# A change to a kernel

A Trainium2 kernel in raw Bass. Each change is traced through the code before it is run; then its result is given, and at the end why.

## The inputs

From the reference program:

~~~python
D_MODEL = 1024
BATCH = 1
SEQ = 512
DEPTH = 2
A_HEADS = 4
A_DK = 64
A_DV = 64
B_HEADS = 8
B_GROUPS = 2
B_HPG = B_HEADS // B_GROUPS
B_DH = 64
C_HEADS = 4
C_DH = 64
MIX_WIDTH = A_HEADS * A_DV + B_HEADS * B_DH + C_HEADS * C_DH
D_FF = 4 * D_MODEL
ROPE_THETA = 500000.0
ROT_DIM = B_DH // 4
EPS = 1e-6
NEG_BIG = -1e30
POS_BIG = 1e30
TINY = 1e-30
HGRN_CHUNK = 64
CMP_BLOCK = 32
CMP_STRIDE = 16
CMP_HIDDEN = 128
SEL_BLOCK = 64
SEL_TOPK = 16
WINDOW = 512
NSA_QBLOCK = 64
FOX_QBLOCK = 128
IN_SPLIT = (
    A_HEADS * A_DK, A_HEADS * A_DK, A_HEADS * A_DV, A_HEADS * A_DV,
    B_HEADS * B_DH,
    B_GROUPS * B_DH, B_GROUPS * B_DH,
    B_GROUPS * B_DH, B_GROUPS * B_DH,
    B_GROUPS * B_DH, B_GROUPS * B_DH,
    3 * B_HEADS,
    C_HEADS * C_DH, C_HEADS * C_DH, C_HEADS * C_DH, C_HEADS,
)
IN_WIDTH = sum(IN_SPLIT)
GRID_W = 64
Q_BLOCK = 128
A_HEAD_DIM = 64
A_ROT = A_HEAD_DIM // 4
A_Q = A_HEADS * 2 * A_HEAD_DIM
A_K = A_HEADS * 2 * A_HEAD_DIM
B_NOPE = 64
def setup_inputs(seed=0):
    out = dict(first_inputs(seed))
    for name, value in second_inputs(seed + 1).items():
        if name != "x":
            out[name + "_2"] = value
    return out
def setup_inputs(seed=0):
    import zlib
    import numpy as np
    out = dict(_drawn_inputs(seed))
    spreads = {}
    factors = {'hgrn_lb_logits': 2.873,
     'hgrn_onorm_g': 4.092,
     'nsa_qn_g': 8.0,
     'nsa_kn_g': 8.0,
     'nsa_cmp_pos': 5.445,
     'fox_qn_g': 5.579,
     'fox_kn_g': 6.067,
     'fox_fb': 27.41,
     'even_lam_q1_2': 7.242,
     'even_lam_k1_2': 8.0,
     'even_lam_q2_2': 8.0,
     'even_lam_k2_2': 6.391,
     'even_subln_g_2': 33.202,
     'even_q_norm_g_2': 8.0,
     'even_w_uq_2': 2.927,
     'even_kv_norm_g_2': 8.0,
     'odd_rel_bias_2': 43.86,
     'b_router_group_2': 6.918,
     'b_router_expert_2': 20.98}
    for name, (base, spread) in spreads.items():
        noise = np.random.default_rng([zlib.crc32(name.encode()), seed]).standard_normal(out[name].shape)
        drawn = base * np.exp(spread * noise) if base else spread * noise
        out[name] = jnp.asarray(drawn.astype(out[name].dtype))
    for name, factor in factors.items():
        out[name] = (out[name] * factor).astype(out[name].dtype)
    return out
~~~

## The kernel

This version passes the check below. Parts that the changes do not touch are left out, as marked.

~~~python
import math
from contextlib import ExitStack
import concourse.bass as bass
from concourse import mybir
F32 = mybir.dt.float32
F32R = mybir.dt.float32r
U32 = mybir.dt.uint32
ALU = mybir.AluOpType
ACT = mybir.ActivationFunctionType
AX = mybir.AxisListType
ADD, SUB, MUL, MAX, MIN = ALU.add, ALU.subtract, ALU.mult, ALU.max, ALU.min
NEG = -1e30
TINY = 1e-30
BOUND = 1e38
S, D = 512, 1024
# ... lines 16 to 29 left out
def constants():
# ... lines 31 to 43 left out
    for i in range(7):
        L = 1 << i
# ... lines 46 to 60 left out
    tok = 2 * (128 * np.arange(4)[None, :, None] + p[:, None, None]) + np.arange(2)[None, None, :]
# ... lines 62 to 76 left out
    def __init__(self, handle, step):
        self.h, self.step, self.n, self.at = handle, step, 0, {}
    def __call__(self, *key):
        self.n += self.step
        self.at[key] = self.n
        return self.h, self.step
class Sigs:
    def __init__(self, nc, ctx):
        self.nc, self.ctx, self.all = nc, ctx, {}
# ... lines 86 to 96 left out
    reciprocal = tensor_copy = memset = bn_stats = bn_aggr = max = max_index = tensor_single_scalar = _none
    tensor_tensor_reduce = dma_start = indirect_dma_start = copy_predicated = then_inc = _none
class Eng:
    def __init__(self, S, real):
        self.S, self.real, self.e, self.seen = S, real, Null(), {}
# ... lines 102 to 112 left out
    def wait_any(self, names, *key):
        if self.counting:
            return
        have = [n for n in names if key in self.S[n].at]
        assert have, (names, key)
        for n in have:
            self.wait_ge(n, *key)
    def then(self, name, inst, *key):
        key = key or ("step", self.S[name].n)
        inst.then_inc(*self.S[name](*key))
        self.wait_ge(name, *key)
    def wait_end(self, stage):
        if self.counting or stage is None:
            return
        for name, sig in self.S.all.items():
            if sig.step == 1 and sig.at["end", stage] > self.seen.get(name, 0):
                self.seen[name] = sig.at["end", stage]
                self.real.wait_ge(sig.h, self.seen[name])
def bc(ap, axis, n):
    a = ap.unsqueeze(axis)
    sh = list(a.shape)
    sh[axis] = n
    return a.broadcast_to(sh)
def lagged(n, *lags):
    for step in range(n + max(lags)):
        for ph, lag in enumerate(lags):
            if 0 <= step - lag < n:
                yield ph, step - lag
# ... lines 141 to 145 left out
class Kern:
    def __init__(self, nc, ctx, A, out, scr):
        self.nc, self.A, self.out, self.xd, self.yd, self.tab = nc, A, out, scr["xd"], scr["yd"], scr["tab"]
        self.total = 52900
        at = (nc.sbuf_base + 31) // 32 * 32
        ctx.enter_context(nc.sbuf_tensor("arena", [128, self.total], F32))
        self.mem = nc.alloc_sbuf_tensor_at("mem", [128, self.total], F32, offset=at)
        self.at, self.rounded = at, {}
        self.memu = ctx.enter_context(nc.sbuf_tensor("memu", [128, 160], U32))
        self.bank = [ctx.enter_context(nc.psum_tensor(f"ps{i}", [128, 512], F32)) for i in range(8)]
        self.osem = {n: ctx.enter_context(nc.semaphore("over_" + n)) for n in
                     ("idx", "w", "row", "gath", "turn", "xt", "up", "sig", "v", "down", "y", "out")}
        self.S = Sigs(nc, ctx)
        self.pe, self.dve, self.act = Eng(self.S, nc.tensor), Eng(self.S, nc.vector), Eng(self.S, nc.scalar)
        self.pool, self.sp = Eng(self.S, nc.gpsimd), Eng(self.S, nc.sync)
        self.top = self.pieces = 0
        self.layout()
    def m(self, off, n, parts=128, p0=0):
        assert off + n <= self.total, (off, n)
        return self.mem[p0:p0 + parts, off:off + n]
    def r(self, off, n):
        assert off + n <= self.total and n <= 4096, (off, n)
        if (off, n) not in self.rounded:
            self.rounded[off, n] = self.nc.alloc_sbuf_tensor_at(f"r{off}_{n}", [128, n], F32R,
                                                                offset=self.at + 4 * off)
        return self.rounded[off, n][:, :]
    def halves(self, off):
        return [self.r(off + 2048 * i, 2048).rearrange("p (k n) -> p k n", k=4) for i in range(2)]
    def block(self, off):
        hs = self.halves(off)
        return lambda kk: hs[kk // 4][:, kk % 4, :]
# ... lines 177 to 181 left out
    def layout(self):
        self.X = self.m(self.alloc(4096), 4096).rearrange("p (t n) -> p t n", t=4)
        self.HTo = self.alloc(4096)
        self.HT = self.m(self.HTo, 4096).rearrange("p (k n) -> p k n", k=8)
        self.slots = [self.alloc(4096) for _ in range(3)]
        self.spare = self.alloc(4096)
# ... lines 188 to 191 left out
        self.ident = const("ident")
# ... lines 193 to 205 left out
        A = self.A
# ... lines 207 to 227 left out
        self.L0 = self.top
# ... lines 229 to 233 left out
        self.chunks, self.where, self.before, self.freed = weight_chunks(self.A), {}, {}, {}
        held, order, at, even = {}, list(self.slots), 0, 0
# ... lines 236 to 265 left out
        sp = self.sp
# ... lines 267 to 286 left out
def dram_chunk(src, k, cols, parts=128):
    c0, n = cols
# ... lines 289 to 307 left out
        for half in range(2):
# ... lines 309 to 338 left out
    def __init__(self, K, name, prev):
        self.K, self.S, self.name, self.prev = K, K.S, name, prev.name if prev else None
        self.setup()
    def setup(self):
        pass
    def pe(self, pe):
        pass
    def act(self, act):
        pass
    def dve(self, dve):
        pass
    def pool(self, pool):
        pass
    def sp(self, sp):
        pass
# ... lines 354 to 356 left out
        K = self.K
# ... lines 358 to 365 left out
    def sp(self, sp):
        K, S = self.K, self.S
        for t in range(4):
            sp.e.dma_start(K.X[:, t, :], K.A["x"][0, 128 * t:128 * t + 128, :]).then_inc(*S["d_x"]("x"))
        for o, i in K.first_loads:
            sp.e.dma_start(o, i).then_inc(*S["d_c"]("c"))
        K.load_weights(-1)
    def pe(self, pe):
        pe.wait_ge("d_c", "c")
    def pool(self, pool):
        pool.wait_ge("d_c", "c")
    def act(self, act):
        K = self.K
# ... lines 379 to 384 left out
        K, S = self.K, self.S
# ... lines 386 to 407 left out
    def __init__(self, K, name, prev, lo, src=None, gain=None, scratch=0):
        self.lo, self.src, self.gain, self.scratch = lo, src, gain, scratch
        super().__init__(K, name, prev)
    def setup(self):
        K = self.K
# ... lines 413 to 417 left out
    def place(self, hs, u):
        return hs[u % 2][:, :, 128 * (u // 2):128 * (u // 2) + 128]
    def ps(self, u):
        return self.K.bank[4 + u % 4][:, :].rearrange("p (k n) -> p k n", k=4)
# ... lines 422 to 424 left out
        K, S = self.K, self.S
# ... lines 426 to 440 left out
        K, S = self.K, self.S
# ... lines 442 to 447 left out
                act.e.activation(self.place(self.hr, u), self.ps(u), ACT.Copy).then_inc(*S["nx_hi"](self.name, u))
# ... lines 449 to 471 left out
        K, S = self.K, self.S
# ... lines 473 to 480 left out
                                  self.ps(u)).then_inc(*S["nx_lo"](self.name, u))
# ... lines 482 to 506 left out
class Job:
    def __init__(self, mode, n, chunk, hi, lo, group, first=True, last=True, acts=None, dves=None):
        self.mode, self.n, self.chunk, self.hi, self.lo = mode, n, chunk, hi, lo
        self.group, self.first, self.last, self.acts, self.dves = group, first, last, acts, dves
# ... lines 511 to 513 left out
    def __init__(self, K, name, prev, jobs, entered=None):
        self.jobs, self.entered = jobs, entered or (prev.name if prev else None)
        super().__init__(K, name, prev)
    def setup(self):
        K = self.K
# ... lines 519 to 521 left out
        for i, (job, kk) in enumerate(self.plan):
# ... lines 523 to 525 left out
        K = self.K
        job, kk = self.plan[i]
# ... lines 528 to 533 left out
        S = self.S
        pe.wait_end(self.entered)
        for i, (job, kk) in enumerate(self.plan):
# ... lines 537 to 556 left out
        for i, (job, kk) in enumerate(self.plan):
# ... lines 558 to 565 left out
        job, kk = self.plan[i]
        w, wh, _ = self.piece(i)
# ... lines 568 to 575 left out
        for i, (job, kk) in enumerate(self.plan):
# ... lines 577 to 595 left out
    def sp(self, sp):
        K = self.K
        K.load_weights(K.names.index(self.jobs[-1].chunk))
def copies(dst, view=lambda ps: ps):
    def acts(act, st, job, j, ps):
        if j % 2 == 0:
            act.e.activation(dst(j), view(ps), ACT.Copy).then_inc(*st.S["dn_ev_a"](st.name, job.group, j))
    def dves(dve, st, job, j, ps):
        if j % 2:
            dve.e.tensor_copy(dst(j), view(ps)).then_inc(*st.S["dn_ev_v"](st.name, job.group, j))
    return {"acts": acts, "dves": dves}
def adds(K, n, alpha=None):
# ... lines 608 to 616 left out
    S, e = K.S, (act or dve).e
# ... lines 618 to 644 left out
        base = K.L0
# ... lines 646 to 649 left out
        self.V = self.PV[:, :, 540:1060].rearrange("p t (s d) -> p t s d", s=8)
# ... lines 651 to 664 left out
        self.SUM, self.mx = K.m(s + 48, 80), K.m(s + 128, 32).rearrange("p (t h) -> p t h", t=4)
# ... lines 666 to 672 left out
    def acts(act, st, job, j, ps):
        if j % 2 == 0:
            for c, n, dst, view in pieces:
                r = act.e.activation(dst(j), view(ps[:, c:c + n]), ACT.Copy)
            r.then_inc(*st.S["dn_ev_a"](st.name, job.group, j))
    def dves(dve, st, job, j, ps):
        if j % 2:
            for c, n, dst, view in pieces:
                r = dve.e.tensor_copy(dst(j), view(ps[:, c:c + n]))
            r.then_inc(*st.S["dn_ev_v"](st.name, job.group, j))
# ... lines 683 to 687 left out
class Mixer(Dense):
# ... lines 689 to 692 left out
        hi, lo = K.block(K.HTo), K.block(F.MIXo)
# ... lines 694 to 701 left out
        jobs = [Job("feat", 512, ("in", F.l, "gates"), hi, lo, 0, acts=self.gates_a)]
        self.group = {}
        for g, (c0, n) in enumerate(PROJ):
# ... lines 705 to 709 left out
        K, F = self.K, self.F
# ... lines 711 to 718 left out
        self.kc, self.sc, self.posb = K.m(s + 416, 128), K.m(s + 544, 256), [K.m(s + 800 + 8 * i, 1) for i in range(2)]
        self.hr = K.m(t, 256).rearrange("p (g i n) -> p g i n", g=2, i=4)
        self.kcd = K.m(t + 256, 256).rearrange("p (g n) -> p g n", g=2)
        K.frees(("cmp", F.l), "np_p", F.l, "hb", 1, 1)
    def sp(self, sp):
        K, S, l = self.K, self.S, self.F.l
        sp.wait_end(self.prev)
        sp.e.dma_start(self.w2, K.A["nsa_cmp_w2"][l].rearrange("w k n -> k w n")).then_inc(*S["d_cw2"](l))
        sp.e.dma_start(self.posr.rearrange("p (w n) -> p w n", w=2), K.A["nsa_cmp_pos"][l].rearrange("w p n -> p w n")).then_inc(*S["d_cpos"](l))
        K.load_weights(K.names.index(("cmp", l)))
# ... lines 729 to 739 left out
        S = self.S
        pe.wait_end(self.entered)
        for i, (job, kk) in enumerate(self.plan):
# ... lines 743 to 769 left out
        for i, (job, kk) in enumerate(self.plan):
# ... lines 771 to 799 left out
        for i, (job, kk) in enumerate(self.plan):
# ... lines 801 to 827 left out
        F, S = self.F, self.S
# ... lines 829 to 833 left out
        F, K, v = self.F, self.K, dve.e
        parts = [(F.KT[1][:, j, :], F.Ff[:, j, :], F.Kf[:, j, :], K.olb[:, F.l, j:j + 1], K.lb[:, F.l, j:j + 1])
                 for j in range(2)]
# ... lines 837 to 848 left out
        F, K, S, sid = self.F, self.K, self.S, self.name
# ... lines 850 to 874 left out
    def dve_masks(self, dve, lev):
        F, K, S, sid, v = self.F, self.K, self.S, self.name, dve.e
        for h in range(4):
# ... lines 878 to 882 left out
            else:
                L = 1 << (lev - 1)
# ... lines 885 to 891 left out
        F, K, S, sid = self.F, self.K, self.S, self.name
# ... lines 893 to 899 left out
        F, K, S, sid = self.F, self.K, self.S, self.name
        for lev, hh in ((8, h), (9, h), (9, 3)):
# ... lines 902 to 913 left out
    def dve_factors(self, dve, lev):
        F, S, sid, v = self.F, self.S, self.name, dve.e
        L = 1 << (lev - 1)
# ... lines 917 to 929 left out
    def pool(self, pool):
        F, S, sid, v = self.F, self.S, self.name, pool.e
# ... lines 932 to 935 left out
        for lev in range(1, 9):
            L = 1 << (lev - 1)
# ... lines 938 to 951 left out
        for _ in head_norm(self.K, act, None, "ho", (self.name,), *self.result()):
            yield
    def result(self):
        K, F = self.K, self.F
# ... lines 956 to 958 left out
        K, F, S, sid, v, g = self.K, self.F, self.S, self.name, dve.e, self.G
# ... lines 960 to 967 left out
        for _ in norm:
# ... lines 969 to 979 left out
        K, F = self.K, self.F
# ... lines 981 to 984 left out
        S, (x, sq, ss) = self.S, self.keys()
# ... lines 986 to 994 left out
        K, S, l, v, (x, sq, ss) = self.K, self.S, self.F.l, dve.e, self.keys()
# ... lines 996 to 1017 left out
        K, F = self.K, self.F
        t, c, n, gn, roped, _ = what
# ... lines 1020 to 1023 left out
        K, units, going = self.K, self.units(), []
# ... lines 1025 to 1043 left out
        K, F, S, l = self.K, self.F, self.S, self.F.l
# ... lines 1045 to 1086 left out
        K, F, S, l = self.K, self.F, self.S, self.F.l
# ... lines 1088 to 1108 left out
        K, F, S, l, v = self.K, self.F, self.S, self.F.l, dve.e
# ... lines 1110 to 1162 left out
        S, l, v = self.S, self.F.l, dve.e
# ... lines 1164 to 1176 left out
class Unit:
    def __init__(self, q, k, nk, mask, v, dv, group, col, first, last, ready=None):
        self.q, self.k, self.nk, self.mask, self.v, self.dv = q, k, nk, mask, v, dv
        self.group, self.col, self.first, self.last, self.ready = group, col, first, last, ready
class Attention(Stage):
    SB, TB, OB = (0, 1, 2), (3, 4), (5, 6, 7)
    def rings(self, off):
        K = self.K
        self.Sb, self.Eb, self.Tb, self.Mb = (
            [K.m(off + 512 * i, 512) for i in r] for r in (range(3), range(3, 7), range(7, 10), range(10, 12)))
# ... lines 1187 to 1192 left out
    def out(self, g):
        return self.K.bank[self.OB[g % len(self.OB)]]
    def pe_first(self, pe):
        pass
    def act_first(self, act):
        pass
    def dve_first(self, dve):
        pass
    def bias(self, dve, u):
        return self.units[u].mask
    def finish(self, dve, g):
        pass
    def pe_step(self, pe, u):
        pass
    def act_step(self, act, u):
        pass
# ... lines 1209 to 1285 left out
class Causal(Stage):
    UNITS, AHEAD = 20, 5
# ... lines 1288 to 1291 left out
    def __init__(self, K, name, prev, F, M):
        self.F, self.M = F, M
        super().__init__(K, name, prev)
# ... lines 1295 to 1377 left out
    def pe_turn(self, pe, key):
        bank, src = self.claim(pe, key), self.source(key)
        for t in range(4):
            r = pe.e.transpose(bank[:, 128 * t:128 * t + 128], src(t), self.K.ident)
        r.then_inc(*self.S["cz_turn"](self.name, *key))
# ... lines 1383 to 1749 left out
class Ffn(Dense):
    def __init__(self, K, name, prev, l, hlo):
# ... lines 1752 to 1757 left out
        jobs, g = [], 0
# ... lines 1759 to 1784 left out
    def relu_v(self, dve, st, job, j, ps):
        S, i, v = self.S, 16 * job.half + 4 * job.c + j, dve.e
        rb = self.R2[i % 4]
# ... lines 1788 to 1798 left out
class Norm(Stage):
    def __init__(self, K, name, prev, gains):
        self.gains = gains
        super().__init__(K, name, prev)
    def act(self, act):
# ... lines 1804 to 1808 left out
        for t in range(4):
            act.e.activation(K.X[:, t, :], K.X[:, t, :], ACT.Identity, bias=nb[:, t:t + 1],
                             scale=self.stats()[1][:, t, 1:2]).then_inc(*S["ln_a"](sid, t))
# ... lines 1812 to 1815 left out
    def dve(self, dve):
        K, S, sid, v = self.K, self.S, self.name, dve.e
        st, mv = self.stats()
# ... lines 1819 to 1840 left out
class Gains:
    def __init__(self, K, l, names, off):
        self.K, self.l, self.names = K, l, (names, l)
        self.gb, self.bb = K.m(off, 1024), K.m(off + 1024, 1024)
# ... lines 1845 to 1848 left out
class Out(Dense):
    def __init__(self, K, name, prev, chunk, lo, alpha=None, gains=None):
        self.loads = gains
        jobs = [Job("tok", 512, (*chunk, n), K.block(K.HTo), K.block(lo), n, **adds(K, n, alpha)) for n in range(2)]
        super().__init__(K, name, prev, jobs)
    def sp(self, sp):
        if self.loads:
            sp.wait_end(self.prev)
            self.loads.load(sp)
        super().sp(sp)
class Even:
    def __init__(self, K):
# ... lines 1861 to 1866 left out
        w0 = self.ro + Attention.SIZE
# ... lines 1868 to 1887 left out
class Diff(Attention):
    def __init__(self, K, name, prev, M):
        self.M = M
        super().__init__(K, name, prev)
    def setup(self):
# ... lines 1893 to 1901 left out
    def maps(self, u, m):
        t, h = divmod(u, 4)
        rows = slice(64 * m, 64 * m + 64)
        return self.M.QT[rows, h, 128 * t:128 * t + 128], self.M.KT[rows, h, :]
    def sp(self, sp):
        sp.wait_end(self.prev)
        for o, i in self.M.loads:
            sp.e.dma_start(o, i).then_inc(*self.S["d_even"]("even"))
    def pe_first(self, pe):
# ... lines 1911 to 1920 left out
    def act_first(self, act):
# ... lines 1922 to 1924 left out
        for k in range(8):
            t, q = divmod(k, 2)
            act.wait_ge("df_p", k)
            act.e.activation((M.QT, M.KT)[q][:, :, 128 * t:128 * t + 128],
                             K.bank[k % 4][:, :].rearrange("p (i n) -> p i n", i=4), ACT.Copy,
                             scale=(0.125, 1.0)[q]).then_inc(*S["df_a"](k))
# ... lines 1931 to 2000 left out
    def rows(self, t):
# ... lines 2002 to 2004 left out
    def dve(self, dve):
# ... lines 2006 to 2008 left out
        for ph, u in lagged(16, 0, 2, 6):
# ... lines 2010 to 2023 left out
            elif ph == 1:
                if u % 2:
# ... lines 2026 to 2028 left out
                    v.tensor_copy(self.Tb[u % 3], K.bank[self.TB[u % 2]][:, :]).then_inc(*S["at_ev_v"](sid, u))
            elif w.last:
                t = w.group
                dve.wait_ge("at_pv", sid, u)
# ... lines 2033 to 2035 left out
class MlaProj(Stage):
    def __init__(self, K, name, prev, M):
        self.M = M
        super().__init__(K, name, prev)
        K.frees(("mla",), "mp_p", "kv", 3, 1)
    def rows(self, t, i):
# ... lines 2042 to 2071 left out
    def act(self, act):
        K, M, S = self.K, self.M, self.S
        act.wait_end(self.prev)
        for t in range(4):
# ... lines 2076 to 2080 left out
            for i, (c0, n) in enumerate(((0, 512), (512, 256))):
                act.wait_ge("mp_p", "q", t, i)
                act.e.activation(M.UQ[:, t, c0:c0 + n], K.bank[1 + i][:, 0:n], ACT.Copy).then_inc(*S["mp_a"]("q", t, i))
            for i in range(2):
                act.wait_ge("mp_p", "kv", t, i)
                act.e.activation(M.UKV[:, t, 512 * i:512 * i + 512], K.bank[3 + i][:, :],
                                 ACT.Copy).then_inc(*S["mp_a"]("kv", t, i))
# ... lines 2088 to 2102 left out
    def sp(self, sp):
        self.K.load_weights(self.K.names.index(("mla",)))
class Mla(Attention):
    def __init__(self, K, name, prev, M, hg):
        self.M, self.hg = M, hg
        super().__init__(K, name, prev)
    def setup(self):
# ... lines 2110 to 2113 left out
        for t in range(4):
            for i in range(4):
                c0 = 128 * (4 * hg + i) + 64
                self.units.append(Unit(M.QT2[:, i, 128 * t:128 * t + 128], M.KT2[:, i, :], 512, None,
                                       lambda j, c0=c0: M.UKV[:, j, c0:c0 + 64], 64, t, 64 * i, i == 0, i == 3))
    def pe_first(self, pe):
        K, M, S, sid, hg = self.K, self.M, self.S, self.name, self.hg
        for t in range(4):
            pe.wait_ge("ml_v", sid, "kf", t)
            for q in range(2):
                if t >= 2:
                    pe.wait_ge("ml_a", sid, t - 2, q)
                for i in range(4):
                    src = M.UQ[:, t, 384 * hg + 96 * i:384 * hg + 96 * i + 96] if q == 0 else M.kf[:, 96 * i:96 * i + 96]
# ... lines 2128 to 2130 left out
    def act_first(self, act):
        K, M, S, sid = self.K, self.M, self.S, self.name
        for t in range(4):
            for q in range(2):
                act.wait_ge("ml_p", sid, t, q)
                act.e.activation((M.QT2, M.KT2)[q][:, :, 128 * t:128 * t + 128],
                                 K.bank[2 * (t % 2) + q][0:96, :].rearrange("p (i n) -> p i n", i=4), ACT.Copy,
                                 scale=(96.0 ** -0.5, 1.0)[q]).then_inc(*S["ml_a"](sid, t, q))
    def dve_first(self, dve):
        M, S, sid, hg, v = self.M, self.S, self.name, self.hg, dve.e
        kv = M.kf.rearrange("p (h d) -> p h d", h=4)
        for t in range(4):
            uk = M.UKV[:, t, 512 * hg:512 * hg + 512].rearrange("p (h d) -> p h d", h=4)
            if t:
                dve.wait_ge("ml_p", sid, t - 1, 1)
            v.tensor_copy(kv[:, :, 0:64], uk[:, :, 0:64]).then_inc(*S["ml_v"](sid, "kn", t))
            v.tensor_copy(kv[:, :, 64:96], bc(M.LC[:, t, 384:416], 1, 4)).then_inc(*S["ml_v"](sid, "kf", t))
    def finish(self, dve, t):
        v, c0 = dve.e, 512 + 256 * self.hg
        r = self.SUM[:, 4 * t:4 * t + 4]
        dve.then("at_f", v.reciprocal(r, r))
# ... lines 2152 to 2226 stand in the diff
        super().__init__(K, name, prev)
    def setup(self):
        K, o = self.K, self.K.L0
        self.wr = K.m(o, 288).rearrange("p (k n) -> p k n", k=8)
        self.rb, self.ei = K.m(o + 288, 36), K.m(o + 324, 32)
        self.lg = K.m(o + 400, 144).rearrange("p (t n) -> p t n", t=4)
        self.oh = K.m(o + 600, 256).rearrange("p (k t n) -> p k t n", k=2, t=4)
        self.gt = K.m(K.HTo + 3900, 8).rearrange("p (t k) -> p t k", t=4)
        self.idf = K.m(o + 924, 8)
# ... lines 2236 to 2238 left out
        def four(at, n):
            return K.m(q0 + at, 4 * n).rearrange("p (t n) -> p t n", t=4)
        self.gp, self.m8, self.ml, self.goh, self.ge, self.i8f = (
            four(*a) for a in ((0, 8), (32, 8), (64, 32), (192, 4), (208, 4), (224, 8)))
        self.a4, self.b4, self.c4 = (four(at, 1)[:, :, 0] for at in (256, 260, 264))
# ... lines 2244 to 2246 left out
    def sp(self, sp):
# ... lines 2248 to 2255 left out
        for t in range(4):
            sp.e.dma_start(K.xd[128 * t:128 * t + 128, :], K.X[:, t, :]).then_inc(*S["d_xd"](l))
# ... lines 2258 to 2284 left out
    def act(self, act):
        S, l = self.S, self.l
        act.wait_ge("rt_v", l, "ge")
        act.e.activation(self.ge, self.ge, ACT.Exp).then_inc(*S["rt_a"](l, "ge"))
        act.wait_ge("rt_v", l, "b4")
        act.e.activation(self.b4, self.b4, ACT.Exp).then_inc(*S["rt_a"](l, "b4"))
# ... lines 2291 to 2299 left out
    def dve(self, dve):
# ... lines 2301 to 2312 left out
        v.tensor_tensor(ge, lg[:, :, 0:4], bc(m8[:, :, 0], 2, 4), SUB).then_inc(*S["rt_v"](l, "ge"))
# ... lines 2314 to 2327 left out
        v.tensor_tensor(b4, m8[:, :, 1], m8[:, :, 0], SUB).then_inc(*S["rt_v"](l, "b4"))
# ... lines 2329 to 2353 left out
class Experts(Stage):
    RING = 4
    def __init__(self, K, name, prev, l, R):
        self.l, self.R = l, R
        super().__init__(K, name, prev)
    def setup(self):
# ... lines 2360 to 2377 left out
    def sp(self, sp):
        self.K.load_weights(self.K.names.index(("moe", self.l, NE - 1, 2)))
# ... lines 2380 to 2406 left out
    def turned(self, half):
        return self.K.bank[2 + half][:, :].rearrange("p (k n) -> p k n", k=4)
    def pe_turn(self, pe, e):
# ... lines 2410 to 2417 left out
    def pe_up(self, pe, e):
        K, S, l = self.K, self.S, self.l
        for i in range(8):
# ... lines 2421 to 2427 left out
            _, wh, wl = self.piece(e, i)
# ... lines 2429 to 2433 left out
    def pe_down(self, pe, e):
# ... lines 2435 to 2438 left out
        for i in range(8, 12):
            pe.wait_ge("ex_wl", l, e, i)
            _, wh, wl = self.piece(e, i)
            k = i - 8
            hh, hl = (a[:, 128 * k:128 * k + 128] for a in (self.HH, self.HL))
# ... lines 2444 to 2467 left out
    def act_high(self, act, n):
        _, e, i = self.turns[n]
# ... lines 2470 to 2472 left out
        w, wh, _ = self.piece(e, i)
# ... lines 2474 to 2513 left out
    def dve_low(self, dve, n):
        _, e, i = self.turns[n]
        dve.wait_ge("ex_wh", self.l, e, i)
        w, wh, wl = self.piece(e, i)
        dve.e.tensor_tensor(wl, w, wh.bitcast(F32), SUB).then_inc(*self.S["ex_wl"](self.l, e, i))
# ... lines 2519 to 2549 left out
class Overflow(Stage):
    def __init__(self, K, name, prev, l, R, E):
        self.l, self.R, self.E = l, R, E
        super().__init__(K, name, prev)
# ... lines 2554 to 2575 left out
    def block(self, e, r):
        K, l, A, s = self.K, self.l, self.K.A, self.K.osem
        nc, o1, bk = K.nc, K.o1, K.bank
        T, V, C, G, Y = nc.tensor, nc.vector, nc.scalar, nc.gpsimd, nc.sync
# ... lines 2580 to 2589 left out
        V.wait_ge(s["idx"], 16)
        V.tensor_single_scalar(ox, oi, 1, ALU.logical_shift_right).then_inc(s["row"], 1)
        V.memset(xg, 0.0).then_inc(s["row"], 1)
# ... lines 2593 to 2603 left out
        for half in range(2):
            V.wait_ge(s["turn"], half + 1)
# ... lines 2606 to 2615 left out
        C.activation(sg, bk[2][:, :], ACT.Exp, scale=-1.0).then_inc(s["sig"], 1)
        V.wait_ge(s["sig"], 1)
        V.tensor_scalar(sg, sg, 1.0, None, ADD).then_inc(s["v"], 1)
        V.wait_ge(s["v"], 1)
        V.reciprocal(sg, sg).then_inc(s["v"], 1)
        V.wait_ge(s["v"], 2)
        V.tensor_tensor(sg, sg, bk[2][:, :], MUL).then_inc(s["v"], 1)
        V.wait_ge(s["v"], 3)
        V.wait_ge(s["up"], 2)
        V.tensor_tensor(hd, sg, bk[3][:, :], MUL).then_inc(s["v"], 1)
# ... lines 2626 to 2631 left out
        for n in range(2):
            V.wait_ge(s["down"], n + 1)
            V.tensor_copy(yy[:, 512 * n:512 * n + 512], bk[4 + n][:, :]).then_inc(s["y"], 1)
# ... lines 2635 to 2644 left out
class Combine(Stage):
    def __init__(self, K, name, prev, l, R, gains):
        self.l, self.R, self.gains = l, R, gains
        super().__init__(K, name, prev)
    def setup(self):
        self.YB = self.K.m(self.K.L0, 8192).rearrange("p (t k n) -> p t k n", t=4, k=2)
    def sp(self, sp):
        K, l = self.K, self.l
        for t in range(4):
            sp.e.dma_start(self.YB[:, t], K.yd[256 * t:256 * t + 256, :].rearrange("(p k) n -> p k n", k=2)).then_inc(
                *self.S["d_yb"](l))
        self.gains.load(sp)
    def act(self, act):
        K, l = self.K, self.l
        for t in range(4):
            act.e.activation(K.X[:, t, :], K.X[:, t, :], ACT.Copy, scale=ALPHA).then_inc(*self.S["cb_a"](l, t))
# ... lines 2661 to 2668 left out
class Finish(Stage):
    def sp(self, sp):
        K = self.K
        sp.wait_end(self.prev)
        for t in range(4):
            sp.e.dma_start(K.out[0, 128 * t:128 * t + 128, :], K.X[:, t, :]).then_inc(*self.S["d_out"]("out"))
        sp.wait_ge("d_out", "out")
def stages(K):
    todo = []
    def add(cls, name, *args, **kw):
        todo.append(cls(K, name, todo[-1] if todo else None, *args, **kw))
        return todo[-1]
    base = K.L0
    add(Setup, "setup")
    for l in range(2):
        F = First(K, l)
        add(Turn, f"norm1_{l}", F.MIXo, gain=K.g[l]["g1"], scratch=F.W)
        M = add(Mixer, f"mixer_{l}", F)
        add(Causal, f"causal_{l}", F, M)
        add(Turn, f"mix_{l}", base, src=lambda t, F=F: F.MIX[:, t, :])
        add(Out, f"out_{l}", ("o", l), base)
        hlo = base + 16384
        add(Turn, f"norm2_{l}", hlo, gain=K.g[l]["g2"], scratch=base + 8192)
        add(Ffn, f"ffn_{l}", l, hlo)
    for l in range(2):
        if l == 0:
            M = Even(K)
            add(Turn, "even_x", M.lo, src=lambda t: K.X[:, t, :])
            hi, lo = K.block(K.HTo), K.block(M.lo)
            add(Dense, "even_proj", [
                Job("tok", 512 if c < 3 else 416, ("even", c), hi, lo, c,
                    **copies(lambda j, c=c: M.QKV[:, j, 512 * c:512 * c + 512] if c < 3 else M.LC[:, j, :]))
                for c in range(4)])
            add(Diff, "diff", M)
            add(MlaProj, "mla_proj", M)
            for hg in range(2):
# ... lines 2705 to 2720 stand in the diff
        R = add(Router, f"router_{l}", l, ln)
        E = add(Experts, f"experts_{l}", l, R)
        add(Overflow, f"overflow_{l}", l, R, E)
        gains = Gains(K, l, "ln2", base + 8192)
        add(Combine, f"combine_{l}", l, R, gains)
        add(Norm, f"ln2_{l}", gains)
    add(Finish, "finish")
    return todo
def build(nc, A, out, scr):
# ... lines 2730 to 2742 left out
def kernel(**inputs):
    import numpy as np
    import concourse.bacc as bacc
    from concourse.bass_utils import run_bass_kernel_spmd
    nc = bacc.Bacc("TRN2", target_bir_lowering=False, num_devices=1)
    data = {n: np.ascontiguousarray(inputs[n]) for n in _INS}
    data.update(constants())
    for n in ("norm1_g", "norm2_g"):
        data[n] = np.ascontiguousarray(data[n].reshape(2, 8, 128).transpose(0, 2, 1))
    data["nsa_cmp_pos"] = np.ascontiguousarray(
# ... lines 2753 to 2762 stand in the diff
        arrays[f"in_{n}"] = a
        A[n] = nc.dram_tensor(f"in_{n}", a.shape, mybir.dt.from_np(a.dtype), kind="ExternalInput").ap()
    out = nc.dram_tensor("out_0", (1, S, D), F32, kind="ExternalOutput").ap()
    scr = {"xd": nc.dram_tensor("xd", (S, D), F32, kind="Internal").ap(),
           "yd": nc.dram_tensor("yd", (2 * S, D), F32, kind="Internal").ap(),
           "tab": [nc.dram_tensor(f"tab{i}", (ROWS, NE), U32, kind="Internal").ap() for i in range(2)]}
    build(nc, A, out, scr)
    r = run_bass_kernel_spmd(nc, [arrays], core_ids=[0])
    return r.results[0]["out_0"]
~~~

## The check

Each version is built for the chip and then run in the instruction-level simulator with its race detector on. The run must end, and the outputs must be finite and agree with the reference within bounds. A version can fail by a data race, a semaphore race, a deadlock, NaN or inf, wrong values, a read of memory that it has not written, or a refusal by the build. The simulator fills memory that was never written with NaN and refuses most reads of bytes that still belong to an earlier tile. The race detector takes semaphore waits and drains, with what follows from them, as order. Queue order serves between TensorE's matmuls and transposes, except in the row-tile case below; on another engine it does not order a compute instruction's write after an earlier compute instruction's read, whatever the distance. It also counts as data races, when nothing orders them, two engines on one PSUM bank and 32-partition quadrant, reads included; two matmuls from different row tiles of one tiling mode into one bank and quadrant; and two Pool instructions in which different Q7 cores both read or both write the same 16 partitions, the cores being counted from each operand's start partition. A wait on an engine's compute instruction covers its earlier compute instructions. Most reads of SBUF or PSUM bytes last written under another tensor's name are refused, padding included.

## Change 1, to the kernel above

~~~diff
--- before.py
+++ after.py
@@ -2152,75 +2152,238 @@
         dve.then("at_fin", v.tensor_tensor(self.M.MIX[:, t, c0:c0 + 256].rearrange("p (h d) -> p h d", h=4),
                                            self.out(t)[:, 0:256].rearrange("p (h d) -> p h d", h=4), bc(r, 2, 64), MUL),
                  self.name, t)
-class Odd(Attention):
+class ColumnTurn(Turn):
+    def __init__(self, K, name, prev, lo, src, into):
+        self.into = into
+        super().__init__(K, name, prev, lo, src=src)
+    def parts(self, u):
+        t = u // 2
+        if self.into:
+            yield (lambda hs: hs[u % 2].rearrange("p k (c r) -> p k r c", r=8)[:, :, 2 * t:2 * t + 2, :],
+                   self.ps(u).rearrange("p k (r c) -> p k r c", r=2))
+            return
+        turned = self.ps(u).rearrange("p k (c r) -> p k r c", r=8)
+        for c0, first, n in ((16 * t + 8, 0, 16),) if t < 3 else ((56, 0, 8), (0, 8, 8)):
+            yield (lambda hs, c0=c0, n=n: hs[u % 2].rearrange("p k (r c) -> p k r c", r=8)[:, :, :, c0:c0 + n],
+                   turned[:, :, :, first:first + n])
+    def act(self, act):
+        act.wait_end(self.prev)
+        for u in range(8):
+            act.wait_ge("nx_turn", self.name, u)
+            for place, ps in self.parts(u):
+                r = act.e.activation(place(self.hr), ps, ACT.Copy)
+            r.then_inc(*self.S["nx_hi"](self.name, u))
+    def dve(self, dve):
+        dve.wait_end(self.prev)
+        for u in range(8):
+            dve.wait_ge("nx_hi", self.name, u)
+            for place, ps in self.parts(u):
+                r = dve.e.tensor_tensor(place(self.lr), ps, place(self.hf), SUB)
+            r.then_inc(*self.S["nx_lo"](self.name, u))
+    def setup(self):
+        super().setup()
+        K = self.K
+        self.hf = [K.m(K.HTo + 2048 * i, 2048).rearrange("p (k n) -> p k n", k=4) for i in range(2)]
+class Odd(Stage):
+    UNITS = 32
+    @staticmethod
+    def memory(K):
+        o = K.L0
+        return (K.m(o, 8192).rearrange("p (t n) -> p t n", t=4),
+                K.m(o + 8192, 4160).rearrange("p (t h d) -> p t h d", t=4, h=16))
+    @staticmethod
+    def jobs(K, lo):
+        S, (QK, V) = K.S, Odd.memory(K)
+        def shifted(c):
+            def acts(act, st, job, j, ps):
+                act.e.activation(QK[0:64, j, 512 * c:512 * c + 512], ps[64:128, :], ACT.Copy,
+                                 scale=0.125).then_inc(*S["dn_ev_a"](st.name, job.group, j))
+            def dves(dve, st, job, j, ps):
+                dve.e.tensor_scalar(QK[64:128, (j + 3) % 4, 512 * c:512 * c + 512], ps[0:64, :], 0.125, None,
+                                    MUL).then_inc(*S["dn_ev_v"](st.name, job.group, j))
+            return {"acts": acts, "dves": dves}
+        hi, lo = K.block(K.HTo), K.block(lo)
+        for c in range(6):
+            if c < 2:
+                how = shifted(c)
+            elif c < 4:
+                how = copies(lambda j, c=c: QK[:, j, 512 * c:512 * c + 512])
+            else:
+                how = copies(lambda j, c=c: V[:, j, 8 * c - 32:8 * c - 24, 0:64],
+                             lambda ps: ps.rearrange("p (h d) -> p h d", d=64))
+            yield Job("tok", 512, ("odd", c), hi, lo, c, **how)
     def setup(self):
         K = self.K
-        o = K.L0
-        self.QKV = K.m(o, 12288).rearrange("p (t n) -> p t n", t=4)
-        self.rings(o + 12288)
-        w0 = o + 12288 + self.SIZE
-        self.TBs = [K.m(w0 + 896 * i, 896) for i in range(2)]
-        self.QK = [K.m(K.HTo + 1024 * i, 1024) for i in range(3)]
-        self.SUM = K.m(K.HTo + 3072, 128)
-        self.units = []
+        o, self.QK, self.V = K.L0 + 12352, *self.memory(K)
+        self.tiles = []
+        for at in (o, o + 3072, K.HTo):
+            self.tiles.append([[K.r(at + 1536 * i + 512 * w, 512) for w in range(3)] for i in range(2)])
+        self.B = [K.m(o + 6144 + 1024 * i, 1024) for i in range(4)]
+        self.Sb = [K.m(o + 10240 + 512 * i, 512) for i in range(3)]
+        self.Eb = [K.m(at, 512) for at in (o + 11776, K.HTo + 3072, K.HTo + 3584)]
+        self.Tb = [K.m(K.spare + 512 * i, 512) for i in range(3)]
+        self.NM = K.m(K.spare + 1536, 64)
+        self.R = K.m(K.spare + 1600, 64)
+        self.due = {}
+        for k in range(2, 16):
+            self.due.setdefault(max(0, 2 * k - 5), []).append(k)
+    def q(self, h):
+        return self.tiles[h // 2 % 3][h % 2][0]
+    def turned(self, k):
+        return self.K.bank[6 if k == 1 else 7]
+    def on_act(self, n):
+        return n % 4 != 3
+    def sp(self, sp):
+        sp.wait_end("ln2_0")
         for h in range(16):
-            hp, hh = divmod(h, 2)
-            rows, qb = slice(64 * hh, 64 * hh + 64), self.QK[hp % 3]
-            for t in range(4):
-                s0 = 64 * (6 - 2 * t)
-                self.units.append(Unit(qb[rows, 128 * t:128 * t + 128], qb[rows, 512:1024], 512,
-                                       self.TBs[h % 2][:, s0:s0 + 512],
-                                       lambda j, h=h: self.QKV[:, j, 2048 + 64 * h:2112 + 64 * h], 64, h, 64 * t,
-                                       t == 0, t == 3))
-    OB = (5, 6)
-    def sp(self, sp):
-        rel = self.K.A["rel"]
-        sp.wait_end(self.prev)
-        for h in range(16):
-            if h >= 2:
-                sp.wait_ge("at_max", self.name, 4 * (h - 2) + 3)
-            tb, s = self.TBs[h % 2], self.S[f"d_rel{h % 2}"]
-            sp.e.dma_start(tb[0:64, :], rel[h, :, 1:15, :].rearrange("c j n -> c (j n)")).then_inc(*s(h))
-            sp.e.dma_start(tb[64:128, :], rel[h, :, 0:14, :].rearrange("c j n -> c (j n)")).then_inc(*s(h))
-    def turn_heads(self, pe, k):
-        K, S, sid, (hp, q) = self.K, self.S, self.name, divmod(k, 2)
-        if k >= 1:
-            pe.wait_ge("od_a", sid, k - 1)
-        for t in range(4):
-            c = 1024 * q + 128 * hp
-            r = pe.e.transpose(K.bank[7][:, 128 * t:128 * t + 128], self.QKV[:, t, c:c + 128], K.ident)
-        r.then_inc(*S["od_p"](sid, k))
-    def evacuate_heads(self, act, k):
-        K, S, sid, (hp, q) = self.K, self.S, self.name, divmod(k, 2)
+            if h >= 4:
+                sp.wait_ge("at_max", self.name, 2 * (h - 4) + 1)
+            sp.e.dma_start(self.B[h % 4], self.K.A["rel"][h]).then_inc(*self.S[f"d_rel{h % 4}"](h))
+    def pe_turn(self, pe, k):
+        K, S, sid, (hp, keys) = self.K, self.S, self.name, (k // 2, k % 2 == 0)
+        if k >= 2:
+            pe.wait_ge("cz_lo", sid, 0 if k == 2 else k - 1)
+        for t in range(4):
+            c = 1024 * keys + 128 * hp
+            r = pe.e.transpose(self.turned(k)[:, 128 * t:128 * t + 128], self.QK[:, t, c:c + 128], K.ident)
+        r.then_inc(*S["cz_turn"](sid, k))
+    def pe_scores(self, pe, n):
+        K, S, sid, (h, half) = self.K, self.S, self.name, divmod(n, 2)
+        q, k1, k2 = self.tiles[h // 2 % 3][h % 2]
+        pe.wait_ge("cz_lo", sid, h // 2 * 2 + 1)
+        pe.wait_ge("cz_dup", sid, h // 2, h % 2)
+        if n >= 3:
+            pe.wait_ge("at_max", sid, n - 3)
+        for u in (2 * half, 2 * half + 1):
+            o = K.bank[n % 3][:, 256 * (u % 2):256 * (u % 2) + 256]
+            qs = q[:, 128 * u:128 * u + 128]
+            for c, k0, w in ((0, 128 * u, 256),) if u < 3 else ((0, 384, 128), (128, 0, 128)):
+                for i, k in enumerate((k1, k2)):
+                    r = pe.e.matmul(o[:, c:c + w], qs, k[:, k0:k0 + w], start=i == 0, stop=i == 1)
+        r.then_inc(*S["at_qk"](sid, n))
+    def pe_weights(self, pe, n):
+        K, S, sid = self.K, self.S, self.name
+        pe.wait_ge("at_exp", sid, n)
+        if n >= 2:
+            pe.wait_any(("at_ev_a", "at_ev_v"), sid, n - 2)
+        for i in range(4):
+            c = slice(128 * i, 128 * i + 128)
+            r = pe.e.transpose(K.bank[3 + n % 2][:, c], self.Eb[n % 3][:, c], K.ident)
+        r.then_inc(*S["at_turn"](sid, n))
+    def pe_values(self, pe, n):
+        K, S, sid, (h, half) = self.K, self.S, self.name, divmod(n, 2)
+        pe.wait_any(("at_ev_a", "at_ev_v"), sid, n)
+        if n == 0:
+            pe.wait_ge("od_one", sid)
+        if half == 0 and h >= 2:
+            pe.wait_ge("at_fin", sid, h - 2)
+        for u in (2 * half, 2 * half + 1):
+            for i in range(2):
+                w = self.Tb[n % 3][:, 256 * (u % 2) + 128 * i:256 * (u % 2) + 128 * i + 128]
+                r = pe.e.matmul(self.out(h)[:, 65 * u:65 * u + 65], w, self.V[:, (u + i) % 4, h, :], start=i == 0,
+                                stop=i == 1)
+        r.then_inc(*S["at_pv"](sid, n))
+    def out(self, h):
+        return self.K.bank[5 + h % 2]
+    def pe(self, pe):
+        pe.wait_end(self.prev)
+        self.pe_turn(pe, 0)
+        self.pe_turn(pe, 1)
+        for n in range(self.UNITS + 4):
+            for k in self.due.get(n, ()):
+                self.pe_turn(pe, k)
+            if n < self.UNITS:
+                self.pe_scores(pe, n)
+            if 0 <= n - 2 < self.UNITS:
+                self.pe_weights(pe, n - 2)
+            if n >= 4:
+                self.pe_values(pe, n - 4)
+    def act_high(self, act, k):
+        S, sid, (hp, keys) = self.S, self.name, (k // 2, k % 2 == 0)
         if hp >= 3:
-            act.wait_ge("at_qk", sid, 8 * (hp - 3) + 7)
-        act.wait_ge("od_p", sid, k)
-        act.e.activation(self.QK[hp % 3][:, 512 * q:512 * q + 512], K.bank[7][:, :], ACT.Copy,
-                         scale=(0.125, 1.0)[q]).then_inc(*S["od_a"](sid, k))
-    def pe_first(self, pe):
-        self.turn_heads(pe, 0)
-        self.turn_heads(pe, 1)
-    def act_first(self, act):
-        self.evacuate_heads(act, 0)
-        self.evacuate_heads(act, 1)
-    def pe_step(self, pe, u):
-        if u % 8 == 0:
-            pe.wait_ge("od_a", self.name, u // 4 + 1)
-        if u % 4 == 0 and u < 56:
-            self.turn_heads(pe, u // 4 + 2)
-    def act_step(self, act, u):
-        if u % 4 == 2 and u < 56:
-            self.evacuate_heads(act, u // 4 + 2)
-    def bias(self, dve, u):
-        dve.wait_ge(f"d_rel{u // 4 % 2}", u // 4)
-        return self.units[u].mask
-    def finish(self, dve, h):
-        v = dve.e
-        r = self.SUM[:, 4 * h:4 * h + 4]
-        dve.then("at_f", v.reciprocal(r, r))
-        dve.then("at_fin", v.tensor_tensor(self.QKV[:, :, 64 * h:64 * h + 64],
-                                           self.out(h)[:, 0:256].rearrange("p (t d) -> p t d", t=4), bc(r, 2, 64), MUL),
-                 self.name, h)
+            act.wait_ge("at_qk", sid, 4 * (hp - 3) + 3)
+        act.wait_ge("cz_turn", sid, k)
+        for i in range(2):
+            rows = slice(64 * i, 64 * i + 64)
+            r = act.e.activation(self.tiles[hp % 3][i][1 if keys else 0][rows, :], self.turned(k)[rows, :], ACT.Copy)
+        r.then_inc(*S["cz_hi"](sid, k))
+    def act(self, act):
+        S, sid = self.S, self.name
+        act.wait_end(self.prev)
+        self.act_high(act, 0)
+        self.act_high(act, 1)
+        for ph, n in lagged(self.UNITS, 0, 2):
+            if ph == 0:
+                for k in self.due.get(n, ()):
+                    self.act_high(act, k)
+                act.wait_ge("at_max", sid, n)
+                if n >= 3:
+                    act.wait_ge("at_turn", sid, n - 3)
+                for i in range(2):
+                    c = slice(256 * i, 256 * i + 256)
+                    r = act.e.activation(self.Eb[n % 3][:, c], self.Sb[n % 3][:, c], ACT.Exp,
+                                         bias=self.NM[:, 2 * n + i:2 * n + i + 1], scale=-1.0)
+                r.then_inc(*S["at_exp"](sid, n))
+            elif self.on_act(n):
+                act.wait_ge("at_turn", sid, n)
+                if n >= 3:
+                    act.wait_ge("at_pv", sid, n - 3)
+                act.e.activation(self.Tb[n % 3], self.K.bank[3 + n % 2][:, :], ACT.Copy).then_inc(*S["at_ev_a"](sid, n))
+    def dve_low(self, dve, k):
+        S, sid, (hp, keys) = self.S, self.name, (k // 2, k % 2 == 0)
+        dve.wait_ge("cz_hi", sid, k)
+        for i in range(2):
+            q, k1, k2 = self.tiles[hp % 3][i]
+            rows, other = slice(64 * i, 64 * i + 64), slice(64 - 64 * i, 128 - 64 * i)
+            hi, low = (k1, k2[rows, :]) if keys else (q, q[other, :])
+            r = dve.e.tensor_tensor(low, self.turned(k)[rows, :], hi[rows, :].bitcast(F32), SUB)
+        r.then_inc(*S["cz_lo"](sid, k))
+    def dve(self, dve):
+        K, S, sid, v = self.K, self.S, self.name, dve.e
+        dve.wait_end(self.prev)
+        self.dve_low(dve, 0)
+        self.dve_low(dve, 1)
+        for ph, n in lagged(self.UNITS, 0, 2, 5):
+            h, half = divmod(n, 2)
+            if ph == 0:
+                dve.wait_ge(f"d_rel{h % 4}", h)
+                dve.wait_ge("at_qk", sid, n)
+                if n >= 3:
+                    dve.wait_ge("at_exp", sid, n - 3)
+                for i in range(2):
+                    c, b = slice(256 * i, 256 * i + 256), 512 * half + 256 * i
+                    r = v.tensor_tensor_reduce(self.Sb[n % 3][:, c], K.bank[n % 3][:, c],
+                                               self.B[h % 4][:, b:b + 256], -1.0, 3e38, ADD, MIN,
+                                               self.NM[:, 2 * n + i:2 * n + i + 1])
+                r.then_inc(*S["at_max"](sid, n))
+                for k in self.due.get(n, ()):
+                    self.dve_low(dve, k)
+            elif ph == 1:
+                if not self.on_act(n):
+                    dve.wait_ge("at_turn", sid, n)
+                    if n >= 3:
+                        dve.wait_ge("at_pv", sid, n - 3)
+                    v.tensor_copy(self.Tb[n % 3], K.bank[3 + n % 2][:, :]).then_inc(*S["at_ev_v"](sid, n))
+            elif half:
+                dve.wait_ge("at_pv", sid, n)
+                o = self.out(h)[:, 0:260].rearrange("p (t d) -> p t d", t=4)
+                r = self.R[:, 4 * h:4 * h + 4]
+                dve.then("at_f", v.reciprocal(r, o[:, :, 64]))
+                v.tensor_tensor(self.QK[:, :, 64 * h:64 * h + 64], o[:, :, 0:64], bc(r, 2, 64),
+                                MUL).then_inc(*S["at_fin"](sid, h))
+    def pool(self, pool):
+        S, sid = self.S, self.name
+        pool.wait_end(self.prev)
+        pool.e.memset(self.V[:, :, :, 64], 1.0).then_inc(*S["od_one"](sid))
+        for hp in range(8):
+            pool.wait_ge("cz_lo", sid, 2 * hp)
+            if hp >= 3:
+                pool.wait_ge("at_qk", sid, 4 * (hp - 3) + 3)
+            for i in range(2):
+                rows, other = slice(64 * i, 64 * i + 64), slice(64 - 64 * i, 128 - 64 * i)
+                _, k1, k2 = self.tiles[hp % 3][i]
+                pool.then("cz_dup", pool.e.tensor_copy(k1[other, :], k2[rows, :].bitcast(F32)))
+                pool.then("cz_dup", pool.e.tensor_copy(k2[other, :], k1[rows, :].bitcast(F32)), sid, hp, i)
 class Router(Stage):
     def __init__(self, K, name, prev, l, ln):
         self.l, self.ln = l, ln.name
@@ -2705,16 +2868,16 @@
                 add(Mla, f"mla_{hg}", M, hg)
             mixed, lo, chunk = lambda t: M.MIX[:, t, :], base, ("even_o",)
         else:
-            lo = base + 12288
-            add(Turn, "odd_x", lo, src=lambda t: K.X[:, t, :])
-            qkv = K.m(base, 12288).rearrange("p (t n) -> p t n", t=4)
-            add(Dense, "odd_proj", [
-                Job("tok", 512, ("odd", c), K.block(K.HTo), K.block(lo), c,
-                    **copies(lambda j, c=c: qkv[:, j, 512 * c:512 * c + 512])) for c in range(6)])
+            lo = base + 12352
+            add(ColumnTurn, "odd_x", lo, lambda t: K.X[:, t, :], True)
+            add(Dense, "odd_proj", list(Odd.jobs(K, lo)))
             add(Odd, "odd")
-            mixed, chunk = lambda t: qkv[:, t, 0:1024], ("odd_o",)
+            mixed, chunk = lambda t: Odd.memory(K)[0][:, t, 0:1024], ("odd_o",)
         gains = Gains(K, l, "ln1", base + 22300)
-        add(Turn, f"mix2_{l}", lo, src=mixed)
+        if l == 0:
+            add(Turn, "mix2_0", lo, src=mixed)
+        else:
+            add(ColumnTurn, "mix2_1", lo, mixed, False)
         add(Out, f"out2_{l}", chunk, lo, alpha=ALPHA, gains=gains)
         ln = add(Norm, f"ln1_{l}", gains)
         add(Turn, f"route_x_{l}", None, src=lambda t: K.X[:, t, :])
@@ -2753,10 +2916,18 @@
         data["nsa_cmp_pos"].reshape(2, 2, 16, 128).transpose(0, 1, 3, 2))
     data["hgrn_lb_logits"] = np.ascontiguousarray(data["hgrn_lb_logits"].reshape(2, 2, 128).transpose(2, 1, 0).reshape(128, 4))
     rb = np.asarray(inputs["odd_rel_bias_2"])[0]
-    rel = np.full((16, 64, 15, 64), NEG, np.float32)
-    for c in range(64):
-        c0 = min(max(c - 8, 0), 48)
-        rel[:, c, :, c0:c0 + 16] = rb[:, :, c0 - c + 15:c0 - c + 31]
+    rel = np.full((16, 128, 4, 2, 128), NEG, np.float32)
+    for p in range(128):
+        r = p % 8
+        for u in range(4):
+            c = (16 * u + 8 + p // 8) % 64
+            c0 = min(max(c - 8, 0), 48)
+            for i in range(2):
+                for kc in range(16 * ((u + i) % 4), 16 * ((u + i) % 4) + 16):
+                    if c0 <= kc < c0 + 16:
+                        at = 8 * (kc % 16)
+                        rel[:, p, u, i, at:at + 8] = rb[:, 7 - r:15 - r, kc - c + 15]
+    rel = rel.reshape(16, 128, 1024)
     data["rel"] = rel
     arrays, A = {}, {}
     for n, a in data.items():
~~~

### Trace

1. Hunks in order.
- `ColumnTurn` is new: PSUM banks 4 to 7 are evacuated with tokens permuted. ScalarE writes `hr`, VectorE writes `lr`, and a new view `hf` lies over `K.HTo`. Semaphores: `nx_turn`, `nx_hi`, `nx_lo`.
- `Odd` is rewritten: QK 8192 and V 4160 words at L0, three sets of F32R tiles, four `B` buffers, `Sb`, `Eb`, `Tb`, `NM`, `R`. Banks 0-2 hold scores, 3-4 transposed weights, 5-6 outputs, and 7 (with 6 for k=1) turned heads. Semaphores: `cz_*`, `at_*`, `od_one`, `d_rel0..3`.
- `stages`: `lo` moves to base+12352, `ColumnTurn` is used twice, and the jobs come from `Odd.jobs`.
- `kernel`: `rel` becomes [16,128,1024].

2. `ColumnTurn` geometry, `into=True`. At u=0 the PSUM view is [128,4,2,64] and the place is `hs[0]` viewed as (c r), rows 0:2, shape [128,4,2,64]. At u=5, t=2 takes rows 4:6 of `hs[1]`. At u=7, rows 6:8. Token order becomes 8c+r. With `into=False`, t=0 covers columns 8:24, t=2 covers 40:56, and t=3 covers 56:64 then 0:8. All 64 columns are written once.

3. Does `hf` read bytes that were written under its own name? Writer: `act.e.activation(place(self.hr), ps, ACT.Copy)`. The consumer of the same bytes is `K.block(K.HTo)`, whose `halves` calls `self.r(off + 2048 * i, 2048)`, a tensor named `r{off}_2048` of dtype F32R. Matmuls in the next stage read through those tensors, so `hr` has to be them. Reader: `dve.e.tensor_tensor(place(self.lr), ps, place(self.hf), SUB)` with `self.hf = [K.m(K.HTo + 2048 * i, 2048)...]`, and `m` slices `self.mem`, a different tensor named "mem". At u=0 the wait on `nx_hi` orders the read after the write, so the last writer is certain: the r tensor. The check refuses most reads of bytes last written under another tensor's name. Elsewhere the same subtraction is written `wh.bitcast(F32)` or `hi[rows, :].bitcast(F32)`, which keeps the name. The base `setup` is left out, but it cannot change what `K.m` returns here. This stands as a finding at the first VectorE instruction of `odd_x`.

4. Projection evacuation. For c<2, ScalarE reads `ps[64:128]` and VectorE reads `ps[0:64]` of one bank: quadrants 2-3 against 0-1, so there is no collision by the Trainium skill's PSUM page, which places collisions per bank and quadrant. Row placement: j=0 puts tokens 64..127 (columns 8-15) in QK[0:64,0]; j=1 puts columns 16-23 in QK[64:128,0]. Query tile u thus holds columns 16u+8 to 16u+23. Bank reuse in `Dense` is left out; `wait_any` itself waits on every signal that has the key.

5. `rel`. For p, r=p%8 and c=(16u+8+p//8)%64. Window columns reach 16u to 16u+31 at most, inside key tiles u and u+1. The removed table gave row index 7-r+kr, and `rb[:, 7 - r:15 - r, ...]` gives the same; the column index kc-c+15 also agrees. For u=3 the key tiles are 3 and 0, as in `((0, 384, 128), (128, 0, 128))`. The offset 256u+128i equals `b`. Values close.

6. Score algebra. `q` holds hi in `rows` and low in `other`; `k1` holds hi and then low, `k2` low and then hi. The two products sum to (qh+ql)(kh+kl). `tensor_tensor_reduce` yields -(s+b) and its minimum; `scale=-1.0` with bias NM gives exp(s-max). The masked 1e30 is finite and exps to 0. In each bank the accumulation groups run one after another, so a later `start` clears only bits that are no longer needed.

7. Rings. Unit 0 has no waits for reuse. Unit 3: PE waits `at_max` 0 for bank 0, VectorE waits `at_exp` 0 for Sb[0], ScalarE waits `at_turn` 0 for Eb[0]. Weights for unit 2 wait for the evacuation of unit 0 in bank 3, and Tb[0] at unit 3 waits `at_pv` 0. Unit 31 follows the same pattern. Output bank 5 for h=2 waits `at_fin` 0. Bank 6 for h=1 starts after `cz_lo` 1, waited in `pe_scores(0)`. k=2 waits `cz_lo` 0 and k=3 waits `cz_lo` 2. Tile set 0 is rewritten at hp=3 after `at_qk` 3, the last unit of heads 0 and 1, and PE had itself waited `cz_dup`. These close.

8. Early `B` loads. `sp.wait_end("ln2_0")` lets B start to fill L0+18496 to L0+22592 before `odd_proj` has ended. `lo` ends at L0+16448 and the QK/V area at L0+12352, so the printed buffers are disjoint. h=4 waits `at_max` 1. `d_rel` has one transfer in flight per semaphore.

9. Pool. `pool.e.memset(self.V[:, :, :, 64], 1.0)` starts at partition 0, so core 4 writes partitions 64-79. The first copy, hp=0 and i=0, writes `k1[64:128]`, counted from partition 64, so core 0 writes 64-79. Is there a wait on `od_one` between them? Pool waits only `cz_lo` 0, whose chain runs VectorE, ScalarE, PE and stage end, none behind the memset. The Trainium skill's GPSIMD page says consecutive Pool instructions are no barrier between cores. If the core rule applies to partitions without shared bytes, this is a second fault, a race. The copies themselves are chained by `then`. This fault comes a stage after the one in step 3, and is less certain since the bytes differ.

10. Space: Odd ends at L0+24640, against L0+24348 for `Gains` at 22300+2048. The constants are left out, so the total cannot be formed; Odd ends about 300 words over that.

11. Weighing. The arithmetic, rings and banks hold. The `hf` read in step 3 comes first in time, on every schedule: bytes written as `r{off}_2048` are read as "mem". The Pool ordering in step 9 would be met later. The forecast is a refused read in `odd_x`, with some doubt because the unprinted `Turn` code does not show how the base class names its read.

Verdict before the run: it reads memory that it has not written, or goes out of bounds (chance of passing: 36 in 100).

### Result

The version read memory that it had not written, or went out of bounds.

~~~text
RuntimeError: Attempt to read data for sbuf tensor mem_49 (id: 7) accessed memory that's potentially conflicting with
  - r4096_2048_53 (line 169, 
~~~

## Trying a fix

Step 3 found this: mem_49 is the `self.hf` view through `K.m`, and r4096_2048_53 is the F32R half at `K.HTo`, 4096. The read must keep the r name, as `K.r` with `bitcast` does. Step 9's missing `od_one` wait is mended too.

~~~diff
--- before.py
+++ after.py
@@ -2184,5 +2184,5 @@
         super().setup()
         K = self.K
-        self.hf = [K.m(K.HTo + 2048 * i, 2048).rearrange("p (k n) -> p k n", k=4) for i in range(2)]
+        self.hf = [K.r(K.HTo + 2048 * i, 2048).bitcast(F32).rearrange("p (k n) -> p k n", k=4) for i in range(2)]
 class Odd(Stage):
     UNITS = 32
@@ -2375,5 +2375,5 @@
         S, sid = self.S, self.name
         pool.wait_end(self.prev)
-        pool.e.memset(self.V[:, :, :, 64], 1.0).then_inc(*S["od_one"](sid))
+        pool.then("od_one", pool.e.memset(self.V[:, :, :, 64], 1.0), sid)
         for hp in range(8):
             pool.wait_ge("cz_lo", sid, 2 * hp)
~~~

`K.r` returns the cached tensor that likely serves `hr`, so write and read share a name in both uses of `ColumnTurn`, with addresses and space unchanged. The Pool wait puts the memset's core 4 before the first copy's core 0 on partitions 64-79; the count of `od_one` stays the same and no cycle arises. Left are a `rearrange` after a `bitcast`, and faults in later stages that the stop hid, such as bank reuse in the unprinted `Dense` code. Chance of passing: 77 in 100.

The patched version passed the check.

The pass confirms that the read through `self.hf` was refused for its name. That hunk changes no address and no value. The `od_one` wait does add order; no run tested it alone, so its need rests on the check's text and not on a run. It gives up at most the memset's overlap with the first copy. A `wait_ge` before the first copy would also serve. That `hr` shares the tensor was a guess, marked likely. No chip ran it.

## Why change 1 failed

The check's text gives the rule: most reads of bytes last written under another tensor's name are refused. Before the change `odd_x` was a plain `Turn`, without the `hf` view that `ColumnTurn` adds, and `Odd` had no Pool work of its own.

Only the checker objects to the name. `r` places its tensor at `self.at + 4 * off` and "mem" starts at `self.at`, so the address is the same, and the wait on `nx_hi` orders the read. A chip run of the failing form: not run.

The trace in hindsight. The forecast was right. Step 3 decided it. The pass settles the doubt left in step 11: with the read of `hf` renamed, no refused read was left.

Step 9 is false in "comes a stage after the one in step 3": `odd_proj` lies between `odd_x` and `odd`, so it is two stages. Step 5 is loose in "The offset 256u+128i equals `b`": `b` is `512 * half + 256 * i`, which is 256u, and it equals the table's 256u+128i only for the first key tile. The 256-word slice from `b` covers both tiles, so the values still close.

Step 9's Pool finding stands by the check's text, which counts such a pair as a race. The stopped run never showed it, and the patched version makes Pool wait for the memset.

Steps 4 and 10 rest partly on left-out lines, and say so.

To carry over. When a change makes an instruction read bytes that another instruction last wrote, check that the read goes through the writer's own tensor, by `bitcast` where the dtype must differ, because most reads of those bytes under another tensor's name are refused by this check even when a wait orders them.
